# A change to a kernel

A Trainium2 kernel in raw Bass. Each change is traced through the code before it is run; then its result is given, and at the end why.

## The inputs

From the reference program:

~~~python
D_MODEL = 1024
BATCH = 1
SEQ = 1024
DEPTH = 1
D_FF = 2816
GLA_HEADS = 4
GLA_DK = D_MODEL // 2
GLA_DV = D_MODEL
GLA_HK = GLA_DK // GLA_HEADS
GLA_HV = GLA_DV // GLA_HEADS
GLA_GATE_RANK = 16
GLA_GATE_NORMALIZER = 16.0
GLA_CHUNK = 64
CONV_DIM = D_MODEL
CONV_WIDTH = 31
SPLIT_SIZES = (GLA_DK, GLA_DK, GLA_DV, GLA_GATE_RANK, GLA_DV, 2 * CONV_DIM, 2 * D_MODEL)
SPLIT_POINTS = tuple(int(s) for s in np.cumsum(SPLIT_SIZES)[:-1])
MIX_IN_WIDTH = int(sum(SPLIT_SIZES))
EPS = 1e-6
kernel_name = "hybrid_gla_conformer_conv_macaron"
_drawn_inputs = setup_inputs
def setup_inputs(seed: int = 0) -> dict:
    key = jax.random.key(seed)
    ks = jax.random.split(key, 24)
    f32 = jnp.float32
    L = DEPTH
    def nrm(k, shape, scale):
        return jax.random.normal(k, shape, f32) * scale
    def gain(k, shape):
        return 1.0 + 0.05 * jax.random.normal(k, shape, f32)
    return {
        "x": jax.random.normal(ks[0], (BATCH, SEQ, D_MODEL), f32),
        "ffn1_pre_g": gain(ks[1], (L, D_MODEL)),
        "ffn1_w_in": nrm(ks[2], (L, D_MODEL, 2 * D_FF), D_MODEL ** -0.5),
        "ffn1_w_out": nrm(ks[3], (L, D_FF, D_MODEL), D_FF ** -0.5),
        "ffn1_post_g": gain(ks[4], (L, D_MODEL)),
        "mix_pre_g": gain(ks[5], (L, D_MODEL)),
        "w_mix_in": nrm(ks[6], (L, D_MODEL, MIX_IN_WIDTH), D_MODEL ** -0.5),
        "gla_w_gate_up": nrm(ks[7], (L, GLA_GATE_RANK, GLA_DK), GLA_GATE_RANK ** -0.5),
        "gla_b_gate": nrm(ks[8], (L, GLA_DK), 0.1),
        "gla_norm_g": gain(ks[9], (L, GLA_HV)),
        "gla_w_proj": nrm(ks[10], (L, GLA_DV, D_MODEL), GLA_DV ** -0.5),
        "conv_dw_w": nrm(ks[11], (L, CONV_WIDTH, CONV_DIM), CONV_WIDTH ** -0.5),
        "conv_dw_b": nrm(ks[12], (L, CONV_DIM), 0.02),
        "conv_ln_g": gain(ks[13], (L, CONV_DIM)),
        "conv_ln_b": nrm(ks[14], (L, CONV_DIM), 0.02),
        "conv_w_proj": nrm(ks[15], (L, CONV_DIM, D_MODEL), CONV_DIM ** -0.5),
        "w_mix_out": nrm(ks[16], (L, D_MODEL, D_MODEL), D_MODEL ** -0.5),
        "mix_post_g": gain(ks[17], (L, D_MODEL)),
        "ffn2_pre_g": gain(ks[18], (L, D_MODEL)),
        "ffn2_w_in": nrm(ks[19], (L, D_MODEL, 2 * D_FF), D_MODEL ** -0.5),
        "ffn2_w_out": nrm(ks[20], (L, D_FF, D_MODEL), D_FF ** -0.5),
        "ffn2_post_g": gain(ks[21], (L, D_MODEL)),
    }
def setup_inputs(seed=0):
    import zlib
    import numpy as np
    out = dict(_drawn_inputs(seed))
    spreads = {}
    factors = {'conv_dw_b': 2.878, 'conv_ln_b': 5.617, 'ffn2_post_g': 3.473}
    for name, (base, spread) in spreads.items():
        noise = np.random.default_rng([zlib.crc32(name.encode()), seed]).standard_normal(out[name].shape)
        drawn = base * np.exp(spread * noise) if base else spread * noise
        out[name] = __import__('jax').numpy.asarray(drawn.astype(out[name].dtype))
    for name, factor in factors.items():
        out[name] = (out[name] * factor).astype(out[name].dtype)
    return out
~~~

## The kernel

This version passes the check below. Parts that the changes do not touch are left out, as marked.

~~~python
import concourse.bass as bass
from concourse import mybir
from contextlib import ExitStack
D, SEQ, DFF = 1024, 1024, 2816
HEADS, DK, DV, RANK = 4, 128, 256, 16
TAPS = 31
EPS = 1e-6
P = 128
KT = D // P
TT = SEQ // P
HALF = SEQ // 2
FB = DFF // P
# ... lines 13 to 19 left out
V_FFN1, V_MIX, V_FFN2, V_CB, V_LG, V_LB, V_BG, V_GN = 0, 8, 16, 24, 32, 40, 48, 52
VROWS = 54
S_HEAD = 0
# ... lines 23 to 36 left out
PRODUCTS = {"P1": ("A11", "B11", "X"), "P2": ("A12", "B21", "X"), "P3": ("S4", "B22", "W"), "P4": ("A22", "T4", "X"),
            "P5": ("S1", "T1", "Z"), "P6": ("S2", "T2", "Y"), "P7": ("S3", "T3", "Y")}
ORDER = ("P1", "P6", "P5", "P2", "P7", "P3", "P4")
SLOTS = [PRODUCTS[p][0] for p in ORDER]
# ... lines 41 to 48 left out
TAKES = ("U2", "U4", "C11", "U3", "C22", "C12", "C21")
# ... lines 50 to 52 left out
W_BASE = (0, 7 * FB - 10, 14 * FB - 13)
T_BASE = (0, 7 * FB - 14, 14 * FB - 21)
S_BASE = (0, 4 * FB - 8)
C_BASE = (0, FB - 2)
O_EXTRA = 16
NM = FB // 2
# ... lines 59 to 69 left out
def products_done(n, j, name):
    if isinstance(j, int) and j < 2:
        return P_BASE[n] + FRONT_P[n].index(name) + 1
    return P_BASE[n] + 7 * j - (3 if n else 6) + ORDER.index(name) + 1
def taken_by(n, j, name):
    if isinstance(j, int) and j < 2:
# ... lines 76 to 81 stand in the diff
    return W_BASE[n] + 7 * j - (3 if n else 10) + SLOTS.index(name) + 1
def fills_of(n, form):
    return N_X * n + 4 * (FILLS if n else XT_FILLS).index(form)
def out_step(l):
    return OUT_ORDER[l // NM], l % NM
# ... lines 87 to 97 left out
OT_EARLY = KT - 2
CT_KS = [7, 3, 0, 1, 2, 4, 5, 6]
OUT_KS = [0, 5, 1, 2, 3, 4, 6, 7]
POOL_TILES = (1, 3, 5)
# ... lines 102 to 111 stand in the diff
def build(nc, x, ffn1_w_in, ffn1_w_out, ffn1_post_g, w_mix_in, gla_w_gate_up, gla_w_proj, conv_w_proj,
          w_mix_out, mix_post_g, ffn2_pre_g, ffn2_w_in, ffn2_w_out, ffn2_post_g, xt_c_in, cols_c, taps_c,
          ident_c, masks_c, out):
    F32, FR, U8 = mybir.dt.float32, mybir.dt.float32r, mybir.dt.uint8
# ... lines 116 to 134 left out
    with ctx:
        BASE = -(-nc.sbuf_base // 32) * 32
        def at(name, kb, shape, dt=F32):
            return nc.alloc_sbuf_tensor_at(name, shape, dt, offset=BASE + int(kb * 1024))
        XH = at("XH", 0, [P, KT, SEQ], FR)
        XL = at("XL", 32, [P, KT, SEQ], FR)
        w_raw = at("w_raw", 64, [P, 2, KT, 256])
        w_h = at("w_h", 80, [P, 2, KT, 256], FR)
# ... lines 143 to 149 stand in the diff
        x_row = at("x_row", 168, [P, 2, HALF])
        o_raw = at("o_raw", 176, [P, 2, D])
        o_h = [at(f"o_h{k}", kb, [P, D], FR) for k, kb in enumerate((64, 0, 8, 16, 24, 72, 192.25, 200.25))]
        o_l = [at(f"o_l{k}", kb, [P, D], FR) for k, kb in enumerate((68, 4, 12, 20, 28, 76, 196.25, 108))]
# ... lines 154 to 160 left out
        XF = {f: (at(f"{f}h", kb, [P, 4, HALF], FR), at(f"{f}l", kb + 8, [P, 4, HALF], FR))
              for f, kb in {"B21": 0, "B22": 16, "T3": 32, "T1": 64, "B11": 144, "T2": 160, "T4": 176}.items()}
        XF["B12"] = (at("B12h", 176, [P, 4, HALF], FR), at("B12l", 184, [P, 4, HALF], FR))
        pw = at("pw", 48, [P, 2, 2, KT, P])
        ws = at("ws", 80, [P, 7, 2, 4, P], FR)
        u3 = at("u3", 108, [P, 2, 512])
        s_sum = at("s_sum", 192, [P, 3, 4, P])
        sb1 = at("sb1", 198, [P, 2, 512])
        u2 = at("u2", 128, [P, 2, 512])
        u4 = at("u4", 132, [P, 2, 512])
        hid = at("hid", 136, [P, 2, 2, 512])
        s_buf = at("s_buf", 112, [P, 4, HALF])
        T1 = at("T1_out", 0, [P, NM, HALF])
        T2 = at("T2_out", 22, [P, NM, HALF])
        B12 = at("B12_out", 64, [P, NM, HALF])
# ... lines 176 to 206 left out
        cols = at("cols", 206.75, [P, 64])
# ... lines 208 to 212 left out
        PU = nc.alloc_psum_tensor("PU", [P, 2, 2, 512], F32)
        PG = nc.alloc_psum_tensor("PG", [P, 2, 1024], F32)
        GL, CACC = PG[:, 0, :], PG[:, 1, :]
        BANK = {"X": [PU[:, p, 0, :] for p in range(2)], "Y": [PU[:, p, 1, :] for p in range(2)],
# ... lines 217 to 221 left out
        XB = [PU[:, 0, 0, :], PU[:, 0, 1, :], PU[:, 1, 1, :], PU[:, 1, 0, :]]
        YB = [PG[:, 0, 0:512], PG[:, 0, 512:1024], PG[:, 1, 0:512], PG[:, 1, 512:1024]]
        MIXB = [OUTB[0], OUTB[1], OUTB[3], OUTB[2]]
        def form_source(name, par):
            if name in ("S1", "S2", "S4"):
                return s_sum[:, ("S1", "S2", "S4").index(name), :, :]
            return {"A11": pw[:, par, 0, 0:4, :], "A12": pw[:, par, 0, 4:8, :],
                    "S3": pw[:, par, 1, 0:4, :], "A21": pw[:, par, 1, 0:4, :], "A22": pw[:, par, 1, 4:8, :]}[name]
# ... lines 230 to 240 left out
        gate_full = [sem("gate_full0"), sem("gate_full1")]
        up_full = [sem("up_full0"), sem("up_full1")]
        form_sum, form_hi, form_lo, p_done = sem("form_sum"), sem("form_hi"), sem("form_lo"), sem("p_done")
        p1_taken, taken, gated0, gated1 = sem("p1_taken"), sem("taken"), sem("gated0"), sem("gated1")
        hid_ready, s_part = sem("hid_ready"), sem("s_part")
        e_stored, o_stored, s_stored = sem("e_stored"), sem("o_stored"), sem("s_stored")
        tr_done, x_hi, x_lo, t12_sum, t34_sum = [sem(n) for n in ("tr_done", "x_hi", "x_lo", "t12_sum", "t34_sum")]
# ... lines 248 to 254 left out
        w0_in, w0_ready, xsq, xsq_sum, x_var, x_eps, x_rstd, x_diag, x_rows, row_copied = [sem(n) for n in (
            "w0_in", "w0_ready", "xsq", "xsq_sum", "x_var", "x_eps", "x_rstd", "x_diag", "x_rows", "row_copied")]
        g_scaled, g_half, x_norm, x_t = sem("g_scaled"), sem("g_half"), sem("x_norm"), sem("x_t")
# ... lines 258 to 282 left out
        def _(sp):
# ... lines 284 to 303 left out
            def residual(q, src, t):
                buf = xt_c[q][:, :] if t % 3 == 2 else xt[:, t % 3, :]
                sp.dma_start(buf, src[:, t, :]).then_inc(x_full[t % 3], 16)
            def store_x(q, dst, done, t):
                sp.wait_ge(x_new, 8 * q + t + 1)
                sp.dma_start(dst[:, t, :], FACC[:, t * D:(t + 1) * D]).then_inc(done[t], 16)
            def post_gain(q, g):
                sp.dma_start(gB[q][:, :], g[0, :].partition_broadcast(P)).then_inc(gb_full, 16)
            def pre_gain(g):
# ... lines 313 to 319 stand in the diff
            def up_raw(par, wv, j):
                sp.dma_start(pw[:, par, 1, :, :], wv[:, :, ds(DFF + j * P, P)]).then_inc(up_full[par], 16)
            def pair_raw(n, j, par, wv):
                if n == 0 and isinstance(j, int) and j == 2:
                    sp.wait_ge(p_done, products_done(0, 0, "U01"))
                else:
                    sp.wait_ge(form_lo, forms_done(n, j - 2, "A22"))
                gate_raw(par, wv, j)
                up_raw(par, wv, j)
            def store_even(n, m, src):
                sp.wait_ge(hid_ready, N_H * n + 4 * m + 2)
                sp.dma_start(f_d[ds(m, 1), :, F_A11, :].rearrange("a p t -> p (a t)"), src).then_inc(e_stored, 16)
            def store_odd_front():
                sp.wait_ge(hid_ready, 4)
                for form, src in ((F_A22, sb1[:, 1, :]), (F_A12, u3[:, 1, :])):
                    sp.dma_start(f_d[ds(0, 1), :, form, :].rearrange("a p t -> p (a t)"), src).then_inc(o_stored, 16)
            def store_odd(n, m):
                sp.wait_ge(hid_ready, N_H * n + 4 * m + 4)
                sp.dma_start(f_d[ds(m, 1), :, F_A22:F_A12 + 1, :].rearrange("a p f t -> p (a f t)"),
                             hid[:, 1, :, :].rearrange("p a t -> p (a t)")).then_inc(o_stored, 16)
            def store_sums(n, m):
                sp.wait_ge(s_part, 4 * NM * n + 4 * m + 4)
                sp.dma_start(f_d[ds(m, 1), :, F_S1:F_S4 + 1, :].rearrange("a p f t -> p (a f t)"),
                             s_buf[:, :, :].rearrange("p f t -> p (f t)")).then_inc(s_stored, 16)
            def hidden_phase(n, wv, ov):
                pair_raw(n, 2, 0, wv)
                if n:
                    store_even(n, 0, u3[:, 0, :])
                pair_raw(n, 3, 1, wv)
# ... lines 349 to 355 stand in the diff
                    pair_raw(n, 2 * i + 2, 0, wv)
                    store_even(n, i, hid[:, 0, 1, :])
                    pair_raw(n, 2 * i + 3, 1, wv)
# ... lines 359 to 391 left out
            def out_phase(n, ov, q, gain, src, dst, done):
                for l in range(RAWS, N_L):
# ... lines 394 to 404 left out
                    if l in (66, 68, 70, 72):
                        store_x(q, dst, done, l // 2 - 33)
                        residual(q, src, l // 2 - 30)
                for t in range(4, TT):
                    store_x(q, dst, done, t)
                    if t + 3 < TT:
                        residual(q, src, t + 3)
# ... lines 412 to 419 stand in the diff
            load_xt(0, 4)
            sp.dma_start(ident[:, :], ident_c).then_inc(ident_in, 16)
            for part in range(len(XT_PARTS[1])):
                load_xt(1, part)
# ... lines 424 to 548 left out
        def _(pe):
# ... lines 550 to 569 left out
            def rank_unit(u, half, ready):
                par, tok, cols = S_HEAD % 2, slice(half * HALF, (half + 1) * HALF), slice(0, 2 * RANK)
# ... lines 572 to 643 left out
            def product(n, name, j, par, slot=None, fills=None):
                form, xform, bank = PRODUCTS[name]
                front = isinstance(j, int) and j < 2
                slot = SLOTS.index(slot or form)
                hi, lo = XF[xform]
# ... lines 649 to 669 left out
            def whole(n, half, up):
# ... lines 671 to 676 left out
                for part in range(2):
                    form, xform = (("A11", "A12"), ("A21", "A22"))[up][part], f"B{part + 1}{half + 1}"
                    slot = SLOTS.index("S3" if form == "A21" else form)
                    hi, lo = XF[xform]
# ... lines 681 to 687 left out
            def x_transposes(n, form):
                tile0 = {"B11": 0, "B21": 0, "B12": 4, "B22": 4, "T1": 0, "T2": 4, "T3": 4, "T4": 0}[form]
                f0 = {"B11": 0, "B21": 4, "B12": 0, "B22": 4, "T1": 0, "T2": 4, "T3": 0, "T4": 4}[form]
                ready = {"B11": (xn_ready, 12), "B12": (xn_ready, 16), "T1": (t12_sum, 4),
                         "T2": (t12_sum, 8), "T3": (t34_sum, 4), "T4": (t34_sum, 8)}
                if form in ("B11", "B21"):
                    pe.wait_ge(y_drained, 14 if form == "B11" else 16)
                if form in ready:
                    pe.wait_ge(*ready[form])
                for k in range(4):
                    r = fills_of(n, form) + k
                    if form == "T3" and k == 2:
                        pe.wait_ge(gated1, FB * n + 1)
                    elif form == "T3" and k == 3:
                        pe.wait_ge(hid_ready, N_H * n + 2)
                    elif form != "B11":
                        pe.wait_ge(x_lo, r - 3)
                    for j in range(4):
# ... lines 706 to 722 stand in the diff
                pe.wait_ge(xsq_sum, 7 * half + 7)
                for c in range(4):
                    last = pe.matmul(BANK["YW"[half]][1][:, c:c + 1], s_x[:, half, c * P:(c + 1) * P], ones_m[:, 0:1],
                                     start=True, stop=True)
                last.then_inc(x_var, 1)
            def x_spread(half):
                pe.wait_ge(x_diag, half + 1)
                pe.matmul(BANK["YW"[half]][1], ones_m[:, :], diag_x[:, half, :], start=True, stop=True).then_inc(x_rows, 1)
            def pair_block(up, half, bank):
                if up:
                    pe.wait_ge(hid_ready, half + 1)
                dst = BANK[bank][1]
                for part in range(2):
                    form, slot = FRONT_W0[2 * up + part]
                    xform = f"B{part + 1}{half + 1}"
                    hi, lo = XF[xform]
                    w = SLOTS.index(slot)
                    pe.wait_ge(form_lo, forms_done(0, 1, form))
                    for k in range(4):
                        pe.wait_ge(x_lo, fills_of(0, xform) + k + 1)
                        pe.matmul(dst, ws[:, w, 0, k, :], hi[:, k, :], start=(part + k == 0), stop=False)
                        pe.matmul(dst, ws[:, w, 0, k, :], lo[:, k, :], start=False, stop=False)
                        last = pe.matmul(dst, ws[:, w, 1, k, :], hi[:, k, :], start=False, stop=(part + k == 4))
                last.then_inc(p_done, 1)
            def first_phase():
# ... lines 748 to 757 stand in the diff
                pair_block(1, 1, "W")
                for name in ORDER:
                    product(0, name, 2, 0, None, fills_of(0, PRODUCTS[name][1]))
                for name in ORDER:
# ... lines 762 to 838 left out
            def head(h, first):
# ... lines 840 to 896 left out
                if first:
                    s1 = S_HEAD + 1
# ... lines 899 to 1007 left out
            for i in range(4):
                for half in range(2):
                    ready = {n: (ct_lo, 8 * half + n + 1) for n in range(KT)} if i == 0 else None
# ... lines 1011 to 1015 left out
        def _(act):
            A = act.activation
            def hi(par, full, used, nblk=2):
# ... lines 1019 to 1084 left out
            def form(n, name, j, par, slot=None, freed=None):
                pairs = FB // 2 * n + (j // 2 if isinstance(j, int) else j[0])
                jj = j if isinstance(j, int) else j[1]
                if name in ("A11", "A12"):
                    act.wait_ge(gate_full[par], 16 * (pairs + 1))
                elif name in ("A21", "A22"):
                    act.wait_ge(up_full[par], 16 * (pairs + 1))
                else:
                    act.wait_ge(form_sum, S_BASE[n] + 4 * (jj - 2 + n) + SUMS.index(name) + 1)
                if freed is not None:
                    act.wait_ge(p_done, freed)
                A(ws[:, SLOTS.index(slot or name), 0, :, :], form_source(name, par), ACT.Copy).then_inc(form_hi, 1)
# ... lines 1097 to 1099 left out
            def x_fill(n, form, ks=range(4)):
                if form == "T4":
                    act.wait_ge(p_done, products_done(n, 0, "U01"))
                for k in ks:
                    act.wait_ge(tr_done, 4 * FILLS.index(form) + k + 1)
                    A(XF[form][0][:, k, :], TB[form][k], ACT.Copy).then_inc(x_hi, 1)
            def copy_p1(n, j, par):
                act.wait_ge(p_done, products_done(n, j, "P1"))
                if not isinstance(j, int) or j >= 2:
                    act.wait_ge(hid_ready, N_H * n + 2 * (j - 1))
                A(sb1[:, par, :], BANK["X"][par], ACT.Copy).then_inc(p1_taken, 1)
            def gate0(n, j, par):
                act.wait_ge(taken, taken_by(n, j, "C11"))
                buf = u3 if isinstance(j, int) and j < 2 else sb1
                A(buf[:, par, :], buf[:, par, :], ACT.Silu).then_inc(gated0, 1)
            def gate1(n, j, par):
                act.wait_ge(taken, taken_by(n, j, "C12"))
                A(u4[:, par, :], u4[:, par, :], ACT.Silu).then_inc(gated1, 1)
# ... lines 1118 to 1131 stand in the diff
                following("A12")
                gate0(n, j, par)
                following("S3")
                following("S4")
                gate1(n, j, par)
                following("A22")
            def x_square(half, k):
                act.wait_ge(xt_in[half][xt_part(half, k)], 16)
# ... lines 1140 to 1156 stand in the diff
            def raw_gate(half):
                act.wait_ge(g_scaled, half + 1)
                buf = (sb1, u3)[half][:, 0, :]
                A(buf, buf, ACT.Silu).then_inc((gated0, gated1)[half], 1)
            def pair_gate(half):
                act.wait_ge(p_done, products_done(0, 1, f"G1{half}"))
                A((sb1, u3)[half][:, 1, :], BANK["XZ"[half]][1], ACT.Silu).then_inc((gated0, gated1)[half], 1)
            def form0(i):
                name, slot = FRONT_W0[i]
                form(0, name, 1, 1, slot)
            def first_front():
                act.wait_ge(cols_in, 16)
                for half in range(2):
                    for k in range(KT):
# ... lines 1171 to 1199 stand in the diff
                    form(n, "S2", 2, 0, None, products_done(n, 1, "P6"))
                    form(n, "S1", 2, 0, None, products_done(n, 1, "P5"))
                    form(n, "A12", 2, 0, None, products_done(n, 0, "G01"))
                    form(n, "S3", 2, 0, None, products_done(n, 1, "P7"))
# ... lines 1204 to 1213 stand in the diff
                hidden_pair(n, FB - 1, 1, None, {"S3": lambda: step_hi(n, 0), "A22": lambda: step_hi(n, 1)})
            def set_free(n, l):
                name, m = out_step(l)
                if m < NM - TAIL.get(name, 1):
                    act.wait_ge(step_done, N_FREED * n + whole_steps(l + 1))
                else:
                    act.wait_ge(o_done, N_OUT * n + 4 * (l // NM) + 4)
            def step_hi(n, l):
# ... lines 1222 to 1226 left out
                if l < 2:
                    act.wait_ge(p_done, products_done(n, FB - 1, "P6"))
# ... lines 1229 to 1276 left out
            def s2(t):
# ... lines 1278 to 1297 left out
            def head(h, first, final):
                u0 = U_HEAD + 16 * h
                g0 = G_HEAD + 16 * h
                def ahead(j, nblk=2):
# ... lines 1302 to 1318 left out
                if first:
                    def og_tmp(half, d, muls):
# ... lines 1321 to 1323 left out
                        bank = PU[:, d, 1 - d, :]
# ... lines 1325 to 1480 left out
            def s1(t):
                square1(t, 1, y_drained, 2 * t + 2)
            def s2(t):
# ... lines 1484 to 1497 left out
        def _(dve):
            TT_, STT, TS = dve.tensor_tensor, dve.scalar_tensor_tensor, dve.tensor_scalar
# ... lines 1500 to 1567 left out
            def x_rest(n, form, ks=range(4)):
                for k in ks:
                    dve.wait_ge(x_hi, N_X * n + 4 * FILLS.index(form) + k + 1)
                    hi, lo = XF[form]
                    TT_(lo[:, k, :], TB[form][k], hi[:, k, :], ALU.subtract).then_inc(x_lo, 1)
            def sums(n, j, par, pairs):
                a11, a12, a21, a22 = (form_source(f, par) for f in ("A11", "A12", "S3", "A22"))
                s1, s2, s4 = (form_source(f, par) for f in ("S1", "S2", "S4"))
                done = S_BASE[n] + 4 * (j - 2 + n)
                dve.wait_ge(gate_full[par], 16 * (FB // 2 * n + pairs + 1))
                dve.wait_ge(up_full[par], 16 * (FB // 2 * n + pairs + 1))
                if not isinstance(j, int) or j > 2 or (n and j == 2):
                    dve.wait_ge(form_lo, forms_done(n, j - 1, "S4"))
                elif n:
                    dve.wait_ge(form_lo, W_BASE[n])
                TT_(s1, a21, a22, ALU.add).then_inc(form_sum, 1)
                TT_(a21, a11, a21, ALU.subtract).then_inc(form_sum, 1)
                dve.wait_ge(form_sum, done + 1)
                TT_(s2, s1, a11, ALU.subtract).then_inc(form_sum, 1)
                dve.wait_ge(form_sum, done + 3)
                TT_(s4, a12, s2, ALU.subtract).then_inc(form_sum, 1)
            def done_product(n, j, name):
                dve.wait_ge(p_done, products_done(n, j, name))
            def take(n, j, par, name):
                front = isinstance(j, int) and j < 2
                c11, c21 = (u3, sb1) if front else (sb1, u3)
                product, needs, buf, dst = {
                    "C11": ("P2", None, sb1, c11), "U2": ("P6", None, sb1, u2), "U4": ("P5", "U2", u2, u4),
                    "U3": ("P7", "U2", u2, c21), "C22": ("P5", "U3", c21, u2), "C12": ("P3", "U4", u4, u4),
                    "C21": ("P4", "U3", c21, c21)}[name]
                done_product(n, j, product)
                if front and name == "U2":
                    dve.wait_ge(t34_sum, 8)
                if needs:
                    dve.wait_ge(taken, taken_by(n, j, needs))
                else:
                    dve.wait_ge(p1_taken, C_BASE[n] + j - 1 + n)
                TT_(dst[:, par, :], BANK[PRODUCTS[product][2]][par], buf[:, par, :], ALU.add).then_inc(taken, 1)
            def hidden1(n, j, par):
                dve.wait_ge(gated1, FB * n + j + 1)
                dve.wait_ge(taken, taken_by(n, j, "C22"))
                if par == 0:
                    dve.wait_ge(e_stored, 16 * NM * n + 16 * pair_of(j))
                elif n or not isinstance(j, int) or j > 1:
                    dve.wait_ge(o_stored, 16 * NM * n + 16 * pair_of(j) + O_EXTRA)
                TT_(hid[:, par, 1, :], u2[:, par, :], u4[:, par, :], ALU.mult).then_inc(hid_ready, 1)
            def hidden0(n, j, par):
                dve.wait_ge(gated0, FB * n + j + 1)
                dve.wait_ge(taken, taken_by(n, j, "C21"))
                TT_(hid[:, par, 0, :], u3[:, par, :], sb1[:, par, :], ALU.mult).then_inc(hid_ready, 1)
            def whole_hidden(n, half):
                done_product(n, 0, f"U0{half}")
                dve.wait_ge((gated0, gated1)[half], FB * n + 1)
                buf = (sb1, u3)[half][:, 0, :]
                TT_(buf, BANK["Y"][0], buf, ALU.mult).then_inc(hid_ready, 1)
# ... lines 1623 to 1630 stand in the diff
                    step_lo(n, 0)
                take(n, j, par, "C12")
                if last:
                    step_lo(n, 1)
                take(n, j, par, "C21")
                hidden1(n, j, par)
                hidden0(n, j, par)
            def hidden_sums(n, m, e, parts=range(4), o=None):
                e0, e1 = e
                o0, o1 = o or (hid[:, 1, 0, :], hid[:, 1, 1, :])
                done = 4 * NM * n + 4 * m
                if 0 in parts:
                    dve.wait_ge(hid_ready, N_H * n + 4 * m + 4)
                    if n or not isinstance(m, int) or m:
                        dve.wait_ge(s_stored, 16 * NM * n + 16 * m)
                    TT_(s_buf[:, 0, :], e0, o0, ALU.add).then_inc(s_part, 1)
                if 1 in parts:
                    TT_(s_buf[:, 2, :], e1, e0, ALU.subtract).then_inc(s_part, 1)
                if 2 in parts:
                    dve.wait_ge(s_part, done + 1)
                    TT_(s_buf[:, 1, :], s_buf[:, 0, :], e1, ALU.subtract).then_inc(s_part, 1)
                if 3 in parts:
                    dve.wait_ge(s_part, done + 3)
                    TT_(s_buf[:, 3, :], o1, s_buf[:, 1, :], ALU.subtract).then_inc(s_part, 1)
            def hidden_phase(n):
                evens = hid[:, 0, 0, :], hid[:, 0, 1, :]
                if n:
# ... lines 1658 to 1661 left out
                    for name in ("C12", "U3", "C22", "C21"):
                        take(n, 1, 1, name)
                    hidden1(n, 1, 1)
                    hidden0(n, 1, 1)
# ... lines 1666 to 1675 stand in the diff
                    sums(n, 2 * i + 2, 0, i + 1)
                    hidden_pair(n, 2 * i + 1, 1)
                    hidden_sums(n, i, evens)
                sums(n, FB - 1, 1, FB // 2 - 1)
# ... lines 1680 to 1713 left out
            def drain(n, name, t):
                q, base = OUT_ORDER.index(name), N_DRAIN * n
                bank = (XB, YB)[q % 2][t]
# ... lines 1717 to 1764 left out
            def w0_scale(i):
                up, k = ((0, slice(0, 4)), (0, slice(4, 8)), (1, slice(0, 8)))[i]
# ... lines 1767 to 1769 left out
            def xsq_add(half, k):
# ... lines 1771 to 1773 left out
                first = sq_x[:, (KT * half) % 4, :] if k == 1 else s_x[:, half, :]
                TT_(s_x[:, half, :], first, sq_x[:, (KT * half + k) % 4, :], ALU.add).then_inc(xsq_sum, 1)
            def x_eps_add(half):
                dve.wait_ge(x_var, half + 1)
                TS(st[:, 8 * half:8 * half + 4], BANK["YW"[half]][1][:, 0:4], EPS, None, ALU.add).then_inc(x_eps, 1)
            def x_diagonal(half):
                dve.wait_ge(x_rstd, half + 1)
                for c in range(4):
                    last = TS(diag_x[:, half, c * P:(c + 1) * P], ident[:, :], st[:, 8 * half + 4 + c:8 * half + 5 + c],
                              float(D), ALU.mult, ALU.mult)
                last.then_inc(x_diag, 1)
            def g_scale(half):
# ... lines 1786 to 1815 stand in the diff
                buf = (sb1, u3)[half][:, 1, :]
                TT_(buf, BANK["YW"[half]][1], buf, ALU.mult).then_inc(hid_ready, 1)
            def first_front():
# ... lines 1819 to 1821 left out
                dve.wait_ge(gate_full[0], 16)
# ... lines 1823 to 1825 left out
                dve.wait_ge(up_full[0], 16)
# ... lines 1827 to 1830 left out
                    xsq_add(1, k)
                dve.wait_ge(ident_in, 16)
                x_diagonal(0)
# ... lines 1834 to 1859 stand in the diff
                sums(n, 1, 1, 0)
                x_rest(n, "B12")
                x_rest(n, "B22")
# ... lines 1863 to 1889 left out
            def taps(h, a, first, last):
                per = 2 * TAPS - 1
                for w in range(first, last):
                    tap = cw[:, ds(8 * w + a + 2 * h, 1)]
                    for half in range(2):
                        n = 2 * w + half
                        tok = slice(half * HALF, (half + 1) * HALF)
                        src = ub[:, a, half * HALF + w:half * HALF + w + HALF]
# ... lines 1898 to 2124 left out
        def _(pool):
            PT, PS = pool.tensor_tensor, pool.tensor_scalar
            def lo(s, par, nblk=2):
# ... lines 2128 to 2130 left out
            def form_rest(n, name, j, par, slot=None):
                pool.wait_ge(form_hi, forms_done(n, j, name))
                i = SLOTS.index(slot or name)
                PT(ws[:, i, 1, :, :], form_source(name, par), ws[:, i, 0, :, :], ALU.subtract).then_inc(form_lo, 1)
# ... lines 2135 to 2139 left out
            def t3_sum(n, t):
                pool.wait_ge(t12_sum, t + 1)
                pool.wait_ge(tr_done, 12)
                PT(quarter(t + 4, 0), quarter(t + 4, 1), quarter(t + 4, 0), ALU.subtract).then_inc(t34_sum, 1)
            def t4_sum(n, t):
                pool.wait_ge(t12_sum, 4 + t + 1)
                PT(quarter(t, 1), quarter(t, 1), quarter(t + 4, 1), ALU.subtract).then_inc(t34_sum, 1)
# ... lines 2147 to 2152 left out
                    t4_sum(n, t)
                front_forms(n, 9, 11)
            def x_pow(half):
# ... lines 2156 to 2186 stand in the diff
                        form_rest(n, name, 2, 0)
                else:
                    first_front()
                for name in SLOTS:
# ... lines 2191 to 2195 left out
            def olo(n):
                k = OUT_KS[n]
                pool.wait_ge(o_hi, n + 1)
                PT(o_l[k][:, :], o_raw[:, n % 2, :], o_h[k][:, :], ALU.subtract).then_inc(o_lo, 1)
# ... lines 2200 to 2268 left out
            def head(h, first, final):
                s0 = S_HEAD + 8 * h
                un = U_HEAD // 2 + 8 * h
                def ahead(j, nblk=2):
# ... lines 2273 to 2379 left out
~~~

## The check

Each version is built for the chip and then run in the instruction-level simulator with its race detector on. The run must end, and the outputs must be finite and agree with the reference within bounds. A version can fail by a data race, a semaphore race, a deadlock, NaN or inf, wrong values, a read of memory that it has not written, or a refusal by the build. The simulator fills memory that was never written with NaN and refuses most reads of bytes that still belong to an earlier tile. The race detector takes semaphore waits and drains, with what follows from them, as order. Queue order serves between TensorE's matmuls and transposes, except in the row-tile case below; on another engine it does not order a compute instruction's write after an earlier compute instruction's read, whatever the distance. It also counts as data races, when nothing orders them, two engines on one PSUM bank and 32-partition quadrant, reads included; two matmuls from different row tiles of one tiling mode into one bank and quadrant; and two Pool instructions in which different Q7 cores both read or both write the same 16 partitions, the cores being counted from each operand's start partition. A wait on an engine's compute instruction covers its earlier compute instructions. Most reads of SBUF or PSUM bytes last written under another tensor's name are refused, padding included.

## Change 1, to the kernel above

~~~diff
--- before.py
+++ after.py
@@ -76,6 +76,8 @@
         return T_BASE[n] + FRONT_T.index(name) + 1
     return T_BASE[n] + 7 * (j - 2 + n) + TAKES.index(name) + 1
 def forms_done(n, j, name):
+    if n == 0 and isinstance(j, int) and j == 2:
+        return W_BASE[n] + 4 + FRONT_W2.index(name) + 1
     if isinstance(j, int) and j < 2:
         front = [f[:2] for f in FRONT_W].index((name, j)) if n else [f[0] for f in FRONT_W0].index(name)
         return W_BASE[n] + front + 1
@@ -102,10 +104,13 @@
 def multiplied(q, t):
     tiles = [(a, b) for a in range(3) for b in POOL_TILES if b < 4 or a == 1]
     return tiles.index((q, t)) + 1
-XT_FILLS = ("B11", "B21", "B12", "B22", "T1", "T3", "T2", "T4")
+XT_FILLS = ("B11", "B21", "B12", "B22", "T2", "T1", "T3", "T4")
 XT_SUMS = ("T1", "T3", "T2", "T4")
-XT_PLACE = {"B11": (0, 0), "B21": (0, 4), "B12": (1, 0), "B22": (1, 4), "T1": (0, 0), "T3": (1, 0), "T2": (1, 4), "T4": (0, 4)}
+XT_PIECE = {"B12": 0, "T3": 0, "B21": 1, "T4": 1, "B11": 2, "T1": 2, "B22": 3, "T2": 3}
+FRONT_W2 = ("S2", "S1", "A11", "A12", "S3", "S4", "A22")
 XT_PARTS = (((0, 1), (1, 2), (2, 4), (4, 6), (6, 8)), ((0, 2), (2, 4), (4, 6), (6, 8)))
+def xt_piece(half, k):
+    return XT_PIECE[f"B{k // 4 + 1}{half + 1}"]
 def xt_part(half, k):
     return next(i for i, (a, b) in enumerate(XT_PARTS[half]) if a <= k < b)
 J_OG0, J_OG1, J_QK, J_V, J_CA, J_CB, J_G0, J_G1 = range(8)
@@ -143,7 +148,9 @@
         w_l = at("w_l", 96, [P, 2, KT, 256], FR)
         FACC = at("FACC", 112, [P, TT * D])
         HW = [at(f"HW{half}", kb, [P, KT, 2, HALF], FR) for half, kb in enumerate((112, 144))]
-        XT = at("XT", 112, [P, KT, SEQ])
+        XT = at("XT", 112, [P, 4, 4, HALF])
+        XN = at("XN", 32, [P, 2, 4, HALF])
+        E = at("E_front", 100, [P, 2, HALF])
         sq_x = at("sq_x", 160, [P, 4, HALF])
         s_x = at("s_x", 64, [P, 2, HALF])
         diag_x = at("diag_x", 192, [P, 2, HALF])
@@ -313,7 +320,7 @@
                 sp.dma_start(gP[:, :], g[0, :].partition_broadcast(P)).then_inc(gain_in, 16)
             def load_xt(half, part):
                 a, b = XT_PARTS[half][part]
-                sp.dma_start(XT[:, a:b, half * HALF:(half + 1) * HALF],
+                sp.dma_start(XT[:, xt_piece(half, a), a % 4:a % 4 + b - a, :],
                              xt_c_in[half, a:b, :, :].rearrange("k p t -> p k t")).then_inc(xt_in[half][part], 16)
             def gate_raw(par, wv, j):
                 sp.dma_start(pw[:, par, 0, :, :], wv[:, :, ds(j * P, P)]).then_inc(gate_full[par], 16)
@@ -349,7 +356,7 @@
                 if n:
                     store_odd(n, 0)
                 else:
-                    store_even(n, 0, u3[:, 0, :])
+                    store_even(n, 0, E[:, 1, :])
                     store_odd_front()
                 store_sums(n, 0)
                 with sp.Fori(1, NM - 1) as i:
@@ -412,8 +419,8 @@
             sp.dma_start(cols[:, 0:VROWS], cols_c).then_inc(cols_in, 16)
             sp.dma_start(pw[:, 0, 0, 0:4, :], w1v[:, 0:4, 0:P]).then_inc(w0_in, 16)
             load_xt(0, 0)
+            load_xt(0, 1)
             sp.dma_start(pw[:, 0, 0, 4:8, :], w1v[:, 4:8, 0:P]).then_inc(gate_full[0], 16)
-            load_xt(0, 1)
             load_xt(0, 2)
             load_xt(0, 3)
             up_raw(0, w1v, 0)
@@ -706,17 +713,17 @@
                         c = (tile0 + j) * D + (f0 + k) * P
                         last = pe.transpose(TB[form][k][:, j * P:(j + 1) * P], FACC[:, c:c + P], ident[:, :])
                     last.then_inc(tr_done, 1)
-            def raw_block(up, half, bank, halfway=None):
+            def raw_block(up, half, bank, spread=None):
                 dst = BANK[bank][0]
                 for k in range(KT):
-                    if k == 4 and halfway:
-                        halfway(half)
+                    if spread is not None and k == (6 if spread else 4):
+                        x_spread(spread)
                     if up == 0:
                         pe.wait_ge(w0_ready, 1 + k // 4)
                         pe.wait_ge(xt_in[half][xt_part(half, k)], 16)
                     elif k == 0:
                         pe.wait_ge(w0_ready, 3)
-                    last = pe.matmul(dst, pw[:, 0, up, k, :], XT[:, k, half * HALF:(half + 1) * HALF],
+                    last = pe.matmul(dst, pw[:, 0, up, k, :], XT[:, xt_piece(half, k), k % 4, :],
                                      start=(k == 0), stop=(k == KT - 1))
                 last.then_inc(p_done, 1)
             def x_mean(half):
@@ -748,10 +755,10 @@
                 pe.wait_ge(const_set, 3)
                 raw_block(0, 0, "X")
                 x_mean(0)
-                raw_block(1, 0, "Y", x_spread)
-                raw_block(0, 1, "Z")
+                raw_block(1, 0, "Y", 0)
                 x_mean(1)
-                raw_block(1, 1, "W", x_spread)
+                raw_block(0, 1, "Z", 1)
+                raw_block(1, 1, "W")
                 pair_block(0, 0, "X")
                 pair_block(1, 0, "Y")
                 pair_block(0, 1, "Z")
@@ -1118,14 +1125,15 @@
             def whole_gate(n, half):
                 act.wait_ge(p_done, products_done(n, 0, f"G0{half}"))
                 A((sb1, u3)[half][:, 0, :], BANK["X"][0], ACT.Silu).then_inc((gated0, gated1)[half], 1)
-            def hidden_pair(n, j, par, ahead, extra=None):
+            def hidden_pair(n, j, par, ahead, extra=None, copy=True):
                 def following(name):
                     if ahead:
                         done = products_done(n, j, next(p for p in ORDER if PRODUCTS[p][0] == name))
                         form(n, name, ahead, 1 - par, None, done)
                     elif extra and name in extra:
                         extra[name]()
-                copy_p1(n, j, par)
+                if copy:
+                    copy_p1(n, j, par)
                 following("A11")
                 following("S2")
                 following("S1")
@@ -1140,17 +1148,17 @@
                 i = KT * half + k
                 if i >= 4:
                     act.wait_ge(xsq_sum, 7 * ((i - 4) // KT) + max((i - 4) % KT, 1))
-                A(sq_x[:, i % 4, :], XT[:, k, half * HALF:(half + 1) * HALF], ACT.Square).then_inc(xsq, 1)
-            def xt_fill(form, ks=range(4)):
-                half, k0 = XT_PLACE[form]
+                A(sq_x[:, i % 4, :], XT[:, xt_piece(half, k), k % 4, :], ACT.Square).then_inc(xsq, 1)
+            def xt_fill(form):
+                src = XN[:, int(form[1]) - 1, :, :] if form in ("B12", "B22") else XT[:, XT_PIECE[form], :, :]
                 if form == "T4":
                     act.wait_ge(p_done, products_done(0, 1, "U11"))
-                for k in ks:
+                for k in range(4):
                     if form[0] == "B":
                         act.wait_ge(x_norm, fills_of(0, form) + k + 1)
-                    else:
-                        act.wait_ge(x_t, 4 * XT_SUMS.index(form) + k + 1)
-                    A(XF[form][0][:, k, :], XT[:, k0 + k, half * HALF:(half + 1) * HALF], ACT.Copy).then_inc(x_hi, 1)
+                    elif k == 0:
+                        act.wait_ge(x_t, XT_SUMS.index(form) + 1)
+                    A(XF[form][0][:, k, :], src[:, k, :], ACT.Copy).then_inc(x_hi, 1)
             def copy_row(half):
                 act.wait_ge(x_rows, half + 1)
                 A(x_row[:, half, :], BANK["YW"[half]][1], ACT.Copy).then_inc(row_copied, 1)
@@ -1171,29 +1179,33 @@
                         x_square(half, k)
                 copy_row(0)
                 raw_gate(0)
-                form0(0)
+                for i in range(4):
+                    form0(i)
                 xt_fill("B11")
-                form0(1)
+                copy_row(1)
                 xt_fill("B21")
-                form0(2), form0(3)
-                copy_row(1)
                 raw_gate(1)
                 xt_fill("B12")
                 xt_fill("B22")
                 pair_gate(0)
+                form(0, "S2", 2, 0)
+                form(0, "S1", 2, 0)
+                xt_fill("T2")
+                form(0, "A11", 2, 0, None, products_done(0, 1, "G11"))
+                pair_gate(1)
                 xt_fill("T1")
+                form(0, "A12", 2, 0, None, products_done(0, 1, "G11"))
                 xt_fill("T3")
-                pair_gate(1)
-                form(0, "A11", 2, 0, None, products_done(0, 1, "G11"))
-                form(0, "S2", 2, 0)
-                xt_fill("T2")
-                form(0, "S1", 2, 0)
-                form(0, "A12", 2, 0, None, products_done(0, 1, "G11"))
+                form(0, "S3", 2, 0, None, products_done(0, 1, "U11"))
+                copy_p1(0, 2, 0)
+                act.wait_ge(s_part, 4)
+                act.wait_ge(e_stored, 16)
+                form(0, "S4", 2, 0)
                 xt_fill("T4")
-                form(0, "S3", 2, 0, None, products_done(0, 1, "U11"))
-                form(0, "S4", 2, 0)
                 form(0, "A22", 2, 0, None, products_done(0, 1, "U11"))
                 act.wait_ge(o_stored, 32)
+                hidden_pair(0, 2, 0, 3, None, False)
+                hidden_pair(0, 3, 1, 4)
             def hidden_phase(n):
                 if n:
                     form(n, "A11", 2, 0, None, products_done(n, 0, "G01"))
@@ -1204,10 +1216,10 @@
                     form(n, "S4", 2, 0, None, products_done(n, 1, "P3"))
                     gate1(n, 1, 1)
                     form(n, "A22", 2, 0, None, products_done(n, 1, "P4"))
+                    act.wait_ge(s_part, 4 * NM * n + 4)
                 else:
                     first_front()
-                act.wait_ge(s_part, 4 * NM * n + 4)
-                with act.Fori(1, FB // 2 - 1) as i:
+                with act.Fori(1 if n else 2, FB // 2 - 1) as i:
                     hidden_pair(n, 2 * i, 0, (i, 2 * i + 1))
                     hidden_pair(n, 2 * i + 1, 1, (i + 1, 2 * i + 2))
                 hidden_pair(n, FB - 2, 0, FB - 1)
@@ -1623,8 +1635,8 @@
             index = {}
             def pair_of(j):
                 return j // 2 if isinstance(j, int) else index["i"]
-            def hidden_pair(n, j, par, last=False):
-                for name in TAKES[:5]:
+            def hidden_pair(n, j, par, last=False, first=0):
+                for name in TAKES[first:5]:
                     if name != "C11" or not isinstance(j, int) or j > 1:
                         take(n, j, par, name)
                 if last:
@@ -1666,10 +1678,8 @@
                     hidden_sums(n, 0, (sb1[:, 0, :], u3[:, 0, :]))
                 else:
                     first_front()
-                    hidden_sums(n, 0, (sb1[:, 0, :], u3[:, 0, :]), range(4), (sb1[:, 1, :], u3[:, 1, :]))
-                    dve.wait_ge(o_stored, 32)
                 dve.wait_ge(e_stored, 16 * NM * n + 16)
-                with dve.Fori(1, FB // 2 - 1) as i:
+                with dve.Fori(1 if n else 2, FB // 2 - 1) as i:
                     index["i"] = i
                     sums(n, 2 * i + 1, 1, i)
                     hidden_pair(n, 2 * i, 0)
@@ -1786,30 +1796,44 @@
                 dve.wait_ge(row_copied, half + 1)
                 dve.wait_ge(p_done, products_done(0, 0, f"G0{half}"))
                 TT_((sb1, u3)[half][:, 0, :], BANK["XZ"[half]][0], x_row[:, half, :], ALU.mult).then_inc(g_scaled, 1)
-            def xt_norm(form, k):
-                half, k0 = XT_PLACE[form]
-                x = XT[:, k0 + k, half * HALF:(half + 1) * HALF]
-                STT(x, x, cols[:, V_FFN1 + k0 + k:V_FFN1 + k0 + k + 1], x_row[:, half, :], ALU.mult, ALU.mult)\
-                    .then_inc(x_norm, 1)
-            def xt_rest(form, k):
-                half, k0 = XT_PLACE[form]
-                dve.wait_ge(x_hi, 4 * XT_FILLS.index(form) + k + 1)
+            def xt_norm(form):
+                half, k0 = int(form[2]) - 1, 4 * (int(form[1]) - 1)
+                if half == 0:
+                    dve.wait_ge(p_done, products_done(0, 0, "U00"))
+                for k in range(4):
+                    x = XT[:, XT_PIECE[form], k, :]
+                    to = XN[:, int(form[1]) - 1, k, :] if half else x
+                    STT(to, x, cols[:, V_FFN1 + k0 + k:V_FFN1 + k0 + k + 1], BANK["YW"[half]][1], ALU.mult, ALU.mult)\
+                        .then_inc(x_norm, 1)
+            def xt_rest(form):
+                src = XN[:, int(form[1]) - 1, :, :] if form in ("B12", "B22") else XT[:, XT_PIECE[form], :, :]
+                dve.wait_ge(x_hi, fills_of(0, form) + 4)
                 hi, lo = XF[form]
-                TT_(lo[:, k, :], XT[:, k0 + k, half * HALF:(half + 1) * HALF], hi[:, k, :], ALU.subtract).then_inc(x_lo, 1)
-            def xt_form(form):
-                half = XT_PLACE[form][0]
-                dve.wait_ge(p_done, products_done(0, 0, f"U0{half}"))
-                xt_norm(form, 0)
-                for k in range(1, 4):
-                    xt_norm(form, k)
-                    xt_rest(form, k - 1)
-                xt_rest(form, 3)
+                TT_(lo[:, :, :], src, hi[:, :, :], ALU.subtract).then_inc(x_lo, 4)
+            def xt_sum(form):
+                t1, t2, t3, t4 = (XT[:, XT_PIECE[f], :, :] for f in ("T1", "T2", "T3", "T4"))
+                dst, a, b = {"T1": (t1, XN[:, 0, :, :], t1), "T3": (t3, XN[:, 1, :, :], XN[:, 0, :, :]),
+                             "T2": (t2, XN[:, 1, :, :], t1), "T4": (t4, t4, t2)}[form]
+                if form == "T1":
+                    dve.wait_ge(x_norm, 16)
+                elif form == "T3":
+                    dve.wait_ge(p_done, products_done(0, 0, "U01"))
+                elif form == "T2":
+                    dve.wait_ge(x_t, 1)
+                else:
+                    dve.wait_ge(x_t, 3)
+                TT_(dst, a, b, ALU.subtract).then_inc(x_t, 1)
+            def form_rest(name):
+                dve.wait_ge(form_hi, forms_done(0, 2, name))
+                i = SLOTS.index(name)
+                TT_(ws[:, i, 1, :, :], form_source(name, 0), ws[:, i, 0, :, :], ALU.subtract).then_inc(form_lo, 1)
             def raw_hidden(half):
                 dve.wait_ge((gated0, gated1)[half], 1)
                 buf = (sb1, u3)[half][:, 0, :]
-                TT_(buf, buf, x_row[:, half, :], ALU.mult).then_inc(g_half, 1)
+                TT_(buf, BANK["YW"[half]][1], buf, ALU.mult).then_inc(g_half, 1)
                 dve.wait_ge(g_half, half + 1)
-                TT_(buf, BANK["YW"[half]][0], buf, ALU.mult).then_inc(hid_ready, 1)
+                dve.wait_ge(p_done, products_done(0, 0, f"U0{half}"))
+                TT_(E[:, half, :], BANK["YW"[half]][0], buf, ALU.mult).then_inc(hid_ready, 1)
             def pair_hidden(half):
                 done_product(0, 1, f"U1{half}")
                 dve.wait_ge((gated0, gated1)[half], 2)
@@ -1834,26 +1858,48 @@
                 for k in range(4, 8):
                     xsq_add(1, k)
                 g_scale(0)
-                xt_form("B11")
-                xt_form("B21")
+                x_eps_add(1)
+                xt_norm("B11")
+                x_diagonal(1)
+                xt_norm("B21")
+                xt_rest("B11")
+                xt_rest("B21")
+                g_scale(1)
                 raw_hidden(0)
-                x_eps_add(1)
-                x_diagonal(1)
-                g_scale(1)
-                xt_form("B12")
-                xt_form("B22")
+                xt_norm("B12")
+                xt_norm("B22")
+                xt_rest("B12")
+                xt_rest("B22")
                 raw_hidden(1)
-                sums(0, 2, 0, 1)
-                for k in range(4):
-                    xt_rest("T1", k)
+                xt_sum("T1")
+                xt_sum("T3")
+                xt_sum("T2")
                 pair_hidden(0)
-                for k in range(4):
-                    xt_rest("T3", k)
-                for k in range(4):
-                    xt_rest("T2", k)
+                xt_rest("T2")
+                dve.wait_ge(form_lo, forms_done(0, 2, "S1"))
+                form_rest("A11")
+                xt_rest("T1")
                 pair_hidden(1)
-                for k in range(4):
-                    xt_rest("T4", k)
+                form_rest("A12")
+                xt_rest("T3")
+                form_rest("S3")
+                dve.wait_ge(x_lo, fills_of(0, "T1") + 4)
+                take(0, 2, 0, "U2")
+                dve.wait_ge(x_lo, fills_of(0, "T3") + 4)
+                hidden_sums(0, 0, (E[:, 0, :], E[:, 1, :]), range(4), (sb1[:, 1, :], u3[:, 1, :]))
+                take(0, 2, 0, "U4")
+                form_rest("S4")
+                xt_sum("T4")
+                take(0, 2, 0, "C11")
+                xt_rest("T4")
+                form_rest("A22")
+                dve.wait_ge(o_stored, 32)
+                dve.wait_ge(e_stored, 16)
+                sums(0, 3, 1, 1)
+                hidden_pair(0, 2, 0, False, 3)
+                sums(0, 4, 0, 2)
+                hidden_pair(0, 3, 1)
+                hidden_sums(0, 1, (hid[:, 0, 0, :], hid[:, 0, 1, :]))
             def front_rest(n):
                 for t in range(4):
                     t1_sum(n, t)
@@ -2156,31 +2202,25 @@
                 pool.wait_ge(x_eps, half + 1)
                 a = 8 * half
                 PT(st[:, a + 4:a + 8], st[:, a:a + 4], half_c[:, 0:4], ALU.pow).then_inc(x_rstd, 1)
-            def xt_sum(form):
-                dst, a, b, ready = {"T1": ("B11", "B12", "B11", "B12"), "T3": ("B12", "B22", "B12", "B22"),
-                                    "T2": ("B22", "B22", "B11", "B22"), "T4": ("B21", "B21", "B22", "B21")}[form]
-                for k in range(4):
-                    out, x, y = [XT[:, XT_PLACE[f][1] + k, XT_PLACE[f][0] * HALF:(XT_PLACE[f][0] + 1) * HALF]
-                                 for f in (dst, a, b)]
-                    pool.wait_ge(x_norm, fills_of(0, ready) + k + 1)
-                    pool.wait_ge(x_lo, fills_of(0, dst) + k + 1)
-                    if form == "T3":
-                        pool.wait_ge(x_t, k + 1)
-                    elif form != "T1":
-                        pool.wait_ge(x_t, 4 * XT_SUMS.index(form) + k - 3)
-                    PT(out, x, y, ALU.subtract).then_inc(x_t, 1)
+            def form_sums(j, par):
+                a11, a12, a21, a22 = (form_source(f, par) for f in ("A11", "A12", "S3", "A22"))
+                s1, s2, s4 = (form_source(f, par) for f in ("S1", "S2", "S4"))
+                pool.wait_ge(gate_full[par], 16 * (j // 2 + 1))
+                pool.wait_ge(up_full[par], 16 * (j // 2 + 1))
+                done = S_BASE[0] + 4 * (j - 2)
+                PT(s1, a21, a22, ALU.add).then_inc(form_sum, 1)
+                PT(a21, a11, a21, ALU.subtract).then_inc(form_sum, 1)
+                pool.wait_ge(form_sum, done + 1)
+                PT(s2, s1, a11, ALU.subtract).then_inc(form_sum, 1)
+                pool.wait_ge(form_sum, done + 3)
+                PT(s4, a12, s2, ALU.subtract).then_inc(form_sum, 1)
             def first_front():
                 x_pow(0)
+                x_pow(1)
                 form_rest(0, "A11", 1, 1), form_rest(0, "A12", 1, 1)
-                x_pow(1)
                 form_rest(0, "A21", 1, 1, "S3"), form_rest(0, "A22", 1, 1)
-                xt_sum("T1")
-                xt_sum("T3")
-                form_rest(0, "A11", 2, 0), form_rest(0, "S2", 2, 0)
-                xt_sum("T2")
-                form_rest(0, "S1", 2, 0), form_rest(0, "A12", 2, 0)
-                xt_sum("T4")
-                form_rest(0, "S3", 2, 0), form_rest(0, "S4", 2, 0), form_rest(0, "A22", 2, 0)
+                form_sums(2, 0)
+                form_rest(0, "S2", 2, 0), form_rest(0, "S1", 2, 0)
             def hidden_phase(n):
                 if n:
                     for name in SLOTS:
~~~

### Trace

1. The diff, hunk by hunk.
- `forms_done` gets a special order for n=0, j=2 (`FRONT_W2`, values 5 to 11). `XT_FILLS` is reordered and `XT_PIECE` replaces `XT_PLACE`.
- `XT` becomes four 8 KiB pieces at 112 to 144. `XN` is new at 32 to 48, `E` at 100 to 104.
- SP: `load_xt` indexing, `store_even` from `E[:, 1, :]`, load order.
- PE: `x_spread(1)` sits inside `raw_block(0, 1, "Z", 1)`, and `x_mean(1)` comes before it.
- ACT: `copy=` flag, new `first_front` order, j=2 and j=3 peeled, loop from 2.
- DVE: `first=` argument, peeled pairs, `xt_norm` from PSUM, 4-wide `xt_rest` with `x_lo` += 4, `xt_sum`, `form_rest`.
- Pool: `form_sums(2, 0)`, and only S2 and S1 of the j=2 rests remain.

2. Does `E` collide with weights? `ws` slot i starts at 80+4i, so 100 is slot 5, S4. The front uses A11, A12, S3, A22 (slots 0, 3, 4, 6). S4 of j=2 is written after `act.wait_ge(s_part, 4)` and `act.wait_ge(e_stored, 16)`, which cover both readers of `E`. Closed by those two lines.

3. Is `XN` safe? Piece 0 of it (32 to 40) is read by the T1 and T3 sums. The T3 fill waits for `x_t` 2, after both. T3's low part covers 40 to 48, last read by the T2 sum. ACT's T2 fill waited for `x_t` 3 before the T3 fill, and `xt_rest("T3")` waits on that fill. Other residents of 32 to 48 in left-out lines cannot be judged.

4. Sums in place. T1 writes piece 2 after `x_norm` 16. That wait covers DVE's earlier `xt_rest("B11")`, and ACT's reads were waited through `x_hi`. T3 overwrites raw B12 after U01. T2 needs `x_t` 1 and T4 needs `x_t` 3. The expressions are B12-B11, B22-B12, B22-T1, B21-T2, as before.

5. PSUM. `xt_norm("B11")` reads `BANK["Y"][1]` after `g_scale(0)` waited for `row_copied` 1, which follows `x_rows` 1. For half 1, `g_scale(1)` waits for `row_copied` 2 first. `x_spread(1)` writes W[1] after `x_diag` 2, which covers `x_eps_add(1)`. `pair_block(1, 0, "Y")` overwrites Y[1] after `hid_ready` 1, behind all DVE reads of it. Each STT or TT has one PSUM tensor input, which is legal.

6. Could the mean/spread order cycle? `x_mean(1)` needs `xsq_sum` 14. DVE reaches it after `x_diagonal(0)`, which needs `x_mean(0)`, Pool's `x_pow(0)` and the loaded `ident`. `x_diagonal(1)` needs U00, already issued on PE, and `x_rstd` 2. No cycle.

7. Buffers under the peeled pair. `u2`/`u4` lie on piece 2, and U2 waits for the T1 `x_lo`. `s_buf` lies on piece 0, and the T3 `x_lo` is waited. `hid` lies on piece 3, last read by the T4 sum, covered by the later wait on `taken`. `copy_p1(0, 2, 0)` overwrites `sb1[:, 0]` after `hid_ready` 2, behind `raw_hidden`. T2's low part covers `x_row`; its wait on `x_hi` follows `x_t` 3, after `g_scale`. The takes run U2, U4, C11, then U3, C22, C12, C21, matching `TAKES`.

8. Does the peeled part deadlock? S4 on ACT needs `s_part` 4. DVE gives it after U2, which needs P1, P6 and `copy_p1`, all before S4 on ACT. U4 needs P5 (S1, T1), and C11 needs P2 (A12, B21). All are available.

9. `form_sum`: Pool produces 1 to 4. DVE's `sums(0, 3, 1, 1)` waits for `form_lo` 10, whose S4 rest followed S4's high part and hence `form_sum` 4. Ordered. In `form_sums`, `PT(s1, a21, a22)` is followed at once by `PT(a21, a11, a21)`, a write after an earlier read with no wait between. By the stated rule this is exposed. The old DVE `sums` had the same shape under a passing check, which makes a report here doubtful but does not prove it absent.

10. `form_lo` now has two producers. Pool gives 5 and 6 (S2, S1). DVE gives 7 to 11, and its first is guarded by `dve.wait_ge(form_lo, forms_done(0, 2, "S1"))`. Then Pool resumes for j=3 with value 12. What orders Pool's j=3 A11 increment after DVE's `form_rest("A22")`?
- Pool's `form_rest` waits only `pool.wait_ge(form_hi, forms_done(n, j, name))`: 21-10+0+1 = 12.
- ACT gives `form_hi` 11 with A22 of j=2, then passes `act.wait_ge(o_stored, 32)`. That store depends on `hid_ready` 4, long past.
- `hidden_pair(0, 2, 0, 3, None, False)` skips the copy and issues A11 of j=3, waiting for `gate_full[1]` 32 and p_done of P1 j=2. SP loads that gate after `form_lo` 4 only. Neither involves `form_lo` 11.
- DVE is meanwhile at `take(0, 2, 0, "C11")`, `xt_rest("T4")`, then `form_rest("A22")`.

So nothing printed orders Pool's increment behind DVE's. Lines 2191 to 2195 of the Pool loop are left out, but they are untouched by the change, from a version where Pool itself did every j=2 rest.

11. Is the gap real in time? After the last T4 copy, ACT does two 512-element copies and Pool one 512-element subtraction. DVE does a 2048-element subtraction and then the A22 rest. At roughly 0.6 µs per ACT copy and 1.1 µs for Pool, Pool ends near 2.4 µs. DVE needs over 2.1 µs for the first alone, then another 0.5. Pool can bring `form_lo` to 11 first.

12. Who waits for 11? SP's `pair_raw(0, 4, 0, ...)` waits `form_lo` at `forms_done(0, 2, "A22")` = 11. Pool's j=3 A11 increment can meet it. It then reloads `pw[:, 0]` while DVE still reads A22 there. The A22 product's wait on PE is in left-out lines. The semaphore race is thus primary, and the data race follows from it.

13. Weighing. Forecast: the unordered increments of `form_lo` by Pool and DVE around value 11 should be reported as a semaphore race. The data race on `pw` is its consequence, and the Pool write-after-read in `form_sums` is the second candidate. The Trainium skill page on Bass-independent rules gives compute semaphores increments of 1; whether `x_lo` += 4 is refused is not stated, and this is a small remaining doubt.

Verdict before the run: it fails with a semaphore race (chance of passing: 9 in 100).

### Result

The version failed with a semaphore race.

~~~text
SemaphoreRace: SP (I-14771) waits for semaphore $122 form_lo >= 11, which can be met by DVE (I-10563) (incremented it to 10), DVE (I-10572) (incremented it to 11) and also by DVE (I-10563) (incremented it to 10), Pool (I-14024) (incremented it to 12): on hardware the wait may pass after either.
~~~

## Trying a fix

Steps 10 and 12 found it. SP's wait for `form_lo` at 11 is the reload for j=4; DVE's 10 and 11 are the S4 and A22 rests of j=2, and Pool's 12 is likely the A11 rest of j=3. Pool needs a wait for 11.

~~~diff
--- before.py
+++ after.py
@@ -2222,4 +2222,5 @@
                 form_sums(2, 0)
                 form_rest(0, "S2", 2, 0), form_rest(0, "S1", 2, 0)
+                pool.wait_ge(form_lo, forms_done(0, 2, "A22"))
             def hidden_phase(n):
                 if n:
~~~

Pool's own 5 and 6 precede the wait, and DVE's 7 to 11 need no Pool rest of j=3, so the wait can be met and Pool's later increments follow all eleven. Remaining risks are faults that the first one hid: order in left-out PE lines. Chance of passing: 77 in 100.

The patched version passed the check.

The pass bears out that Pool resumed too early. The patched version was not run on a chip. The patch cures the fault: Pool's later increments of `form_lo` now follow DVE's 11. It gives up the overlap of Pool's j=3 rests with DVE's rests of j=2. The try's reading of 12 as the A11 rest of j=3 leans on left-out lines of Pool's loop, as "likely" says.

## Why change 1 failed

The deciding rule is the one behind the message: a wait for at least a count must not be met with the help of an increment that it does not count and that is ordered neither after the wait nor after the increments that it does count. Before the change Pool did every j=2 rest itself, so one engine's order kept the counts apart.

A chip could be harmed too (not run): the code lets SP reload `pw[:, 0]` while DVE may still read A22 in it, and the Trainium skill's architecture page calls unsynchronised access to the same memory a real hazard.

The trace in hindsight. The forecast was right. Step 10 decided it, step 12 named SP's wait for 11, and step 11's estimate only showed the overtaking to be plausible.

Step 10, "SP loads that gate after `form_lo` 4 only": SP's queue also holds the earlier `sp.wait_ge(p_done, products_done(0, 0, "U01"))`. Neither involves `form_lo` 11, so the finding stands.

Step 13, "page on Bass-independent rules": no such page exists. Increments of 1 stand in the Trainium skill's page on kernel development and optimization.

Pool's j=3 loop and PE's waits in `product` lay in left-out lines. The patched version keeps `.then_inc(x_lo, 4)` and the unwaited pair in `form_sums`, so the check accepts both. That settles nothing about the chip.

To carry over. When part of a counted series moves to another engine on the same semaphore, check both handovers, to the new producer and back to the old one. At each, the increments of the engine that takes over must be ordered after the other engine's last count, or after every wait that they could help to meet early. A wait for that last count is the direct way, and other waits that imply the same order also serve.
